# A change to a kernel

A Trainium2 kernel in raw Bass. Each change is traced through the code before it is run; then its result is given, and at the end why.

## The inputs

From the reference program:

~~~python
D_MODEL = 1024
BATCH = 1
SEQ = 256
DEPTH = 2
DEC_BATCH = 8
DEC_SEQ = 4
PAST_LEN = 2048
PAGE_SIZE = 128
N_A_LAYERS = DEPTH // 2
N_B_LAYERS = DEPTH - N_A_LAYERS
N_DENSE = (DEPTH + 1) // 2
N_MOE = DEPTH // 2
CONV_CH = D_MODEL
CONV_W = 31
HEAD_DIM = 64
N_HEADS = D_MODEL // HEAD_DIM
N_KV_HEADS = 4
GROUP = N_HEADS // N_KV_HEADS
WINDOW = 128
BLOCK = WINDOW
NUM_BUCKETS = 32
MAX_DISTANCE = 128
D_FF = 2816
N_EXPERTS = 8
TOP_K = 2
D_FF_EXPERT = 3584
EPS = 1e-6
kernel_name = 'yoco_conformer_swa_sink_moe_step'
_drawn_inputs = setup_inputs
def setup_inputs(seed: int = 0) -> dict:
    key = jax.random.key(seed)
    ks = iter(jax.random.split(key, 40))
    def nrm(shape, scale):
        return jax.random.normal(next(ks), shape, jnp.float32) * scale
    def gain(shape):
        return 1.0 + nrm(shape, 0.02)
    HD = N_HEADS * HEAD_DIM
    return {
        'x_prompt': nrm((BATCH, SEQ, D_MODEL), 1.0),
        'x_sample': nrm((DEC_BATCH, DEC_SEQ, D_MODEL), 1.0),
        'state_conv': nrm((N_A_LAYERS, DEC_BATCH, CONV_W - 1, CONV_CH), 0.5),
        'cache_k_win': nrm((DEC_BATCH, WINDOW, N_KV_HEADS, HEAD_DIM), 1.0),
        'cache_v_win': nrm((DEC_BATCH, WINDOW, N_KV_HEADS, HEAD_DIM), 1.0),
        'g_conv_norm': gain((N_A_LAYERS, D_MODEL)),
        'w_pw1': nrm((N_A_LAYERS, D_MODEL, 2 * CONV_CH), D_MODEL ** -0.5),
        'b_pw1': nrm((N_A_LAYERS, 2 * CONV_CH), 0.02),
        'w_dw': nrm((N_A_LAYERS, CONV_W, CONV_CH), CONV_W ** -0.5),
        'b_dw': nrm((N_A_LAYERS, CONV_CH), 0.02),
        'g_ln': gain((N_A_LAYERS, CONV_CH)),
        'b_ln': nrm((N_A_LAYERS, CONV_CH), 0.02),
        'w_pw2': nrm((N_A_LAYERS, CONV_CH, D_MODEL), CONV_CH ** -0.5),
        'b_pw2': nrm((N_A_LAYERS, D_MODEL), 0.02),
        'g_kv_norm': gain((D_MODEL,)),
        'w_kv': nrm((D_MODEL, 2 * N_KV_HEADS * HEAD_DIM), D_MODEL ** -0.5),
        'g_k_norm': gain((HEAD_DIM,)),
        'g_attn_norm': gain((N_B_LAYERS, D_MODEL)),
        'w_q': nrm((N_B_LAYERS, D_MODEL, HD), D_MODEL ** -0.5),
        'g_q_norm': gain((N_B_LAYERS, HEAD_DIM)),
        'sinks': nrm((N_B_LAYERS, N_HEADS), 1.0),
        'w_o': nrm((N_B_LAYERS, HD, D_MODEL), HD ** -0.5),
        'rel_bias': nrm((NUM_BUCKETS, N_HEADS), 0.5),
        'g_ffn_norm': gain((N_DENSE, D_MODEL)),
        'w_gate': nrm((N_DENSE, D_MODEL, D_FF), D_MODEL ** -0.5),
        'w_up': nrm((N_DENSE, D_MODEL, D_FF), D_MODEL ** -0.5),
        'w_down': nrm((N_DENSE, D_FF, D_MODEL), D_FF ** -0.5),
        'g_moe_norm': gain((N_MOE, D_MODEL)),
        'w_router': nrm((N_MOE, D_MODEL, N_EXPERTS), D_MODEL ** -0.5),
        'w_e_gate': nrm((N_MOE, N_EXPERTS, D_MODEL, D_FF_EXPERT), D_MODEL ** -0.5),
        'w_e_up': nrm((N_MOE, N_EXPERTS, D_MODEL, D_FF_EXPERT), D_MODEL ** -0.5),
        'w_e_down': nrm((N_MOE, N_EXPERTS, D_FF_EXPERT, D_MODEL), D_FF_EXPERT ** -0.5),
    }
def setup_inputs(seed=0):
    import zlib
    import numpy as np
    out = dict(_drawn_inputs(seed))
    spreads = {}
    factors = {'g_kv_norm': 8.09,
     'g_attn_norm': 27.073,
     'g_q_norm': 35.761,
     'sinks': 18.446,
     'g_ffn_norm': 3.633,
     'b_ln': 2.754,
     'g_moe_norm': 8.0}
    for name, (base, spread) in spreads.items():
        noise = np.random.default_rng([zlib.crc32(name.encode()), seed]).standard_normal(out[name].shape)
        drawn = base * np.exp(spread * noise) if base else spread * noise
        out[name] = __import__('jax').numpy.asarray(drawn.astype(out[name].dtype))
    for name, factor in factors.items():
        out[name] = (out[name] * factor).astype(out[name].dtype)
    return out
~~~

## The kernel

This version passes the check below. Parts that the changes do not touch are left out, as marked.

~~~python
from contextlib import ExitStack
import numpy as np
import concourse.bass as bass
from concourse import mybir
F32 = mybir.dt.float32
F32R = mybir.dt.float32r
I32 = mybir.dt.int32
ALU = mybir.AluOpType
ACT = mybir.ActivationFunctionType
AX = mybir.AxisListType
P = 128
D = 1024
KT_D = D // P
SEQ, NB, DS = 256, 8, 4
NS = NB * DS
T = SEQ + NS
TT = [(0, 128), (128, 128), (256, NS)]
CW = 31
HD, NH, NKV, GR = 64, 16, 4, 4
WIN = 128
FF, FE, NE, TOP_K = 2816, 3584, 8, 2
FT = FF // P
FH = FT // 2
EPS = 1e-6
MASKED = -1e30
UNIT = 2048
BPU = UNIT // P
CH = 256
NCH = FE // CH
UPE = 3 * NCH
LAND, RING = 6, 4
RAW = 4
SLOTS = 128
PASSES = -(-T // SLOTS)
GATES_AT = KT_D + 2
NOT_HERE = 4096.0
PE_CONV = 3
POOL_CONV = 1
DVE_CONV = KT_D - PE_CONV
TAPS_BETWEEN = 6
TAPS = 8
GROUPS = [range(a, min(a + TAPS, CW)) for a in range(0, CW, TAPS)]
DOWN_UNITS = -(-KT_D * FH // BPU)
U_PW1 = 0
U_PW2 = U_PW1 + KT_D
U_GU = [U_PW2 + KT_D // 2, 0]
U_DOWN = [U_GU[0] + FH, 0]
U_GU[1] = U_DOWN[0] + DOWN_UNITS
U_DOWN[1] = U_GU[1] + FH
U_K = U_DOWN[1] + DOWN_UNITS
U_V = U_K + 1
U_Q = U_V + 1
U_O = U_Q + KT_D // 2
DENSE = U_O + KT_D // 2
DOWN_LAST = KT_D * FH - BPU * (DOWN_UNITS - 1)
VEC = {}
# ... lines 57 to 62 left out
NVEC = _at
CON = {}
# ... lines 65 to 69 left out
NCON = _at
NREL = 33
RLEN = 384
def build(nc, io):
    with ExitStack() as ctx:
        def sb(name, shape, dt=F32, stack=ctx):
            return stack.enter_context(nc.sbuf_tensor(name, shape, dt))
        def sem(name):
            return ctx.enter_context(nc.semaphore(name))
        bank = [ctx.enter_context(nc.psum_tensor(f"bank{i}", [P, 512], F32)) for i in range(8)]
        STAT, MEAN = bank[7], bank[6]
# ... lines 81 to 83 left out
        X = sb("X", [P, KT_D, T])
# ... lines 85 to 93 left out
        def phase(*tensors):
            phases[0] += 1
            with ExitStack() as stack:
                return [sb(f"{n}_{phases[0]}", s, dt, stack) for n, s, dt in tensors]
# ... lines 98 to 117 left out
        QZ = raw_flat[:, 0:16 * 64].rearrange("p (n b r) -> p n b r", n=2, b=NB)
# ... lines 119 to 122 left out
        pTn = stats[:].rearrange("p a t -> p (a t)")[0:NS, 0:512]
        moe = [("d_hi0", [P, UNIT], F32R), ("d_hi1", [P, UNIT], F32R),
               ("d_lo0", [P, UNIT], F32R), ("d_lo1", [P, UNIT], F32R),
               ("H_tok", [P, 3, D], F32), ("pick", [P, 3, SLOTS], F32), ("PG", [P, 3, SLOTS], F32),
               ("PT", [SLOTS, T], F32), ("slot_of", [P, 3, PASSES * NE + 1], F32),
               ("gate_of", [P, 3, PASSES * NE + 1], F32), ("lg", [P, 6, 3, NE], F32), ("rt", [P, 3], F32),
               ("cmp", [P, 2, 3, NE, NE], F32), ("top", [P, 16], F32), ("trips", [1, 2], I32)]
        (d_hi0, d_hi1, d_lo0, d_lo1, H_tok, pick, PG, PT, slot_of, gate_of, lg, rt, cmp_, top, trips,
         xe_hi, xe_lo, silu_g, he, heT_hi, heT_lo, oe) = phase(
            *moe, ("xe_hi", [P, D], F32R), ("xe_lo", [P, D], F32R), ("silu_g", [P, CH], F32),
            ("he", [SLOTS, CH], F32), ("heT_hi", [P, CH], F32R), ("heT_lo", [P, CH], F32R),
            ("oe", [SLOTS, D], F32))
        Hm = phase(*moe, ("Hm", [P, KT_D, T], F32))[-1]
        d_hi, d_lo = [d_hi0, d_hi1], [d_lo0, d_lo1]
        def v(name, k=0, n=1):
            a = VEC[name][0] + k
            return vec[:, a:a + n]
        def c(name):
            return con[:, CON[name][0]:CON[name][1]]
        ident = c("ident")
# ... lines 143 to 149 left out
        d_used = sem("d_used")
# ... lines 151 to 180 left out
        hm_ready, lg_done, lg_ready, htok_done, htok_ready, ex_ready, sel_ready, pos_done, route_ready = (
            sem(n) for n in ("hm_ready", "lg_done", "lg_ready", "htok_done", "htok_ready", "ex_ready",
                             "sel_ready", "pos_done", "route_ready"))
        PG_ready = sem("PG_ready")
        P_ready, gathered, xe_hi_ready, xe_ready, PT_done, PT_ready = (
            sem(n) for n in ("P_ready", "gathered", "xe_hi_ready", "xe_ready", "PT_done", "PT_ready"))
        esilu_ready, he_ready, heT_done, heT_hi_ready, heT_ready = (
            sem(n) for n in ("esilu_ready", "he_ready", "heT_done", "heT_hi_ready", "heT_ready"))
        oe_ready, y_done, y_added = (
            sem(n) for n in ("oe_ready", "y_done", "y_added"))
        stored, conv_stored, kv_stored = sem("stored"), sem("conv_stored"), sem("kv_stored")
        STEPS = [(0, 0), (0, 1), (1, 0), (1, 1), None, (2, 0), (2, 1), (3, 0), (3, 1)]
        TURNS = [0]
# ... lines 194 to 196 left out
        OUT_STEPS = [i for i, _step in enumerate(STEPS) if _step is None or _step[0] % 2 == 1]
        FIRST_UNITS = [(0, 0), (0, 1), (1, 0), (1, 1)]
        def sample_out(rows, ng, i):
            return bank[6][rows, 256 * ng:256 * ng + 256].rearrange("p (b i g t) -> p i g b t", b=NB, i=2, g=GR)[:, i]
        def sample_rows(dst, rows, ng):
            return dst[rows, GR * ng:GR * ng + GR, SEQ:T].rearrange("p g (b t) -> p g b t", b=NB)
        def h_number(a, k):
            return KT_D * a + k if a < 3 else 3 * KT_D + 2 * k + (a - 3)
        def toeplitz(head, n_heads, rows, first, cols):
            per_head = P * RLEN
            return bass.AP(tensor=io["rel_rows"].tensor, offset=head * per_head + first,
                           ap=[[RLEN - 1, rows], [per_head, n_heads], [1, cols]])
        block = ctx.enter_context(nc.Block())
        @block.sync
        def _(sp):
            for i in range(4):
                sp.dma_start(X[:, 2 * i:2 * i + 2, :], io["x"][:, 2 * i:2 * i + 2, :]).then_inc(in_x[i], 16)
            for n in range(DENSE):
                if n >= LAND:
                    sp.wait_ge(split, n - LAND + 1)
                cols = UNIT
                if n in (U_DOWN[0] + DOWN_UNITS - 1, U_DOWN[1] + DOWN_UNITS - 1):
                    cols = DOWN_LAST * P
                sp.dma_start(land[n % LAND][:, 0:cols], io["w_dense"][n, :, 0:cols]).then_inc(landed[n % LAND], 16)
            def expert_pass(first_trip):
                with sp.Fori(0, NE) as e:
                    trip = sp.snap(first_trip + e)
                    for u in range(UPE):
                        ch, j = divmod(u, 3)
                        if u < LAND:
                            sp.wait_ge(split, DENSE - LAND + 1 + u)
                        if j < 2:
                            sp.wait_ge(split, trip * (2 * NCH) + (DENSE + 2 * (ch - 2) + j + 1))
                        else:
                            sp.wait_ge(d_split, trip * NCH + (ch + 1))
                        slot = (DENSE + u) % LAND
                        sp.dma_start(land[slot][:], io["w_expert"][bass.ds(e, 1), u, :, :].rearrange(
                            "a p n -> (a p) n")).then_inc(landed[slot], 16)
            expert_pass(0)
            sp.wait_ge(route_ready, 1)
            passes = sp.value_load(trips[0:1, 0:1], min_val=1, max_val=PASSES)
            with sp.If(passes > 1):
                with sp.Fori(1, passes) as p:
                    expert_pass(p * NE)
            n_trips = sp.value_load(trips[0:1, 1:2], min_val=NE, max_val=PASSES * NE)
            for half in range(2):
                sp.wait_ge(y_added, n_trips * KT_D + 4 * (half + 1))
                sp.dma_start(io["y"][:, 4 * half:4 * half + 4, :], X[:, 4 * half:4 * half + 4, :]).then_inc(stored, 16)
            sp.wait_ge(stored, 32)
            sp.wait_ge(conv_stored, 32)
            sp.wait_ge(kv_stored, 80)
        @block.tensor
        def _(pe):
            def mm3(out, w, x, start, stop):
                pe.matmul(out, w[0], x[0], start=start, stop=False)
                pe.matmul(out, w[0], x[1], start=False, stop=False)
                return pe.matmul(out, w[1], x[0], start=False, stop=stop)
            def wblock(n, i):
                a, b = i * P, (i + 1) * P
                return w_hi[n % RING][:, a:b], w_lo[n % RING][:, a:b]
            def H(k, a=0, b=T):
                return H_hi[:, k, a:b], H_lo[:, k, a:b]
            def G(k):
                return G_hi[:, k, :], G_lo[:, k, :]
            def wait_h(a, k):
                m = h_number(a, k)
                pe.wait_ge(h_ready[m % 2], m // 2 + 1)
            def mean_part(q, k):
                pe.wait_ge(sq_ready, KT_D * q + k + 1)
                pe.matmul(STAT[:, 0:T], c("mean_d"), sq[:, k % 2, :], start=(k == 0),
                          stop=(k == KT_D - 1)).then_inc(sq_summed, 1)
# ... lines 268 to 373 left out
            def head_mean(i):
                pe.wait_ge(kq_sq, i + 1)
                if i >= 2:
                    pe.wait_ge(kq_sd, i - 1)
                pe.matmul(bank[4 + i % 2][:, 0:T], c("mean_head"), sq[:, i % 2, :], start=True,
                          stop=True).then_inc(kq_ms, 1)
# ... lines 380 to 491 left out
            def route_sums(k):
                pe.wait_ge(sq_ready, KT_D * 4 + k + 1)
                pe.wait_ge(hm_ready, k + 1)
                if k == 0:
                    pe.wait_ge(PT_ready, 1)
                    pe.matmul(STAT[:, 0:32], ident, PT[:, 0:32], start=True, stop=False)
                for i, (t0, nt) in enumerate(TT):
                    last = pe.matmul(STAT[0:nt, i:i + 1], sq[:, k % 2, t0:t0 + nt], c("mean_d")[:, 0:1],
                                     start=False, stop=False)
                last.then_inc(sq_summed, 1)
                for i, (t0, nt) in enumerate(TT):
                    last = pe.matmul(STAT[0:nt, 8 + NE * i:8 + NE * i + NE], Hm[:, k, t0:t0 + nt], router[:, k, :],
                                     start=False, stop=False)
                if k == KT_D - 1:
                    pe.matmul(STAT[:, 0:32], ident, PT[:, 0:32], start=False, stop=True).then_inc(lg_done, 1)
            def to_tokens(k):
                if k >= 4:
                    pe.wait_ge(htok_ready, 3)
                for i, (t0, nt) in enumerate(TT):
                    last = pe.transpose(bank[4 + i][0:nt, P * (k % 4):P * (k % 4) + P], Hm[:, k, t0:t0 + nt], ident)
                if k % 4 == 3:
                    last.then_inc(htok_done, 1)
# ... lines 514 to 542 left out
                m = TT[j][1]
                last = pe.matmul(STAT[:, 64:64 + NE], c("ones")[0:m, :], sel[0:m, j, :], start=(j == 0), stop=(j == 2))
            last.then_inc(pos_done, 1)
            def gather(h):
                for k in range(4):
                    for j, (t0, nt) in enumerate(TT):
                        last = pe.matmul(bank[4 + h][:, P * k:P * k + P],
                                         H_tok[0:nt, j, (4 * h + k) * P:(4 * h + k + 1) * P],
                                         pick[0:nt, j, :], start=(j == 0), stop=(j == 2))
                last.then_inc(gathered, 1)
            def turn_gates():
                for j, (t0, nt) in enumerate(TT):
                    last = pe.transpose(bank[7][:, t0:t0 + nt], PG[0:nt, j, :], ident[0:nt, 0:nt])
                last.then_inc(PT_done, 1)
            pe.wait_ge(htok_ready, 6)
            pe.wait_ge(P_ready, 1)
            gather(0)
            gather(1)
            pe.wait_ge(route_ready, 1)
            n_trips = pe.value_load(trips[0:1, 1:2], min_val=NE, max_val=PASSES * NE)
            def back(trip, k, out=bank[7], banks=1):
                pe.wait_ge(oe_ready, trip * 2 + 2)
                pe.wait_ge(PT_ready, trip + 1)
                if k >= banks:
                    pe.wait_ge(y_added, trip * KT_D + (k - banks + 1))
                pe.matmul(out[:, 0:T], oe[:, P * k:P * k + P], PT[:, :], start=True, stop=True).then_inc(y_done, 1)
            with pe.Fori(0, n_trips) as trip:
                def gate_up(ch, h):
                    n = DENSE + 2 * ch + h
                    pe.wait_ge(split, trip * (2 * NCH) + n + 1)
                    for k in range(4):
                        kk = 4 * h + k
                        last = mm3(bank[ch % 2][:, :], (xe_hi[:, kk * P:kk * P + P], xe_lo[:, kk * P:kk * P + P]),
                                   (w_hi[n % RING][:, 512 * k:512 * k + 512], w_lo[n % RING][:, 512 * k:512 * k + 512]),
                                   kk == 0, kk == KT_D - 1)
                    last.then_inc(used, 1)
                def turn(ch):
                    pe.wait_ge(he_ready, trip * NCH + ch + 1)
                    for k in range(2):
                        last = pe.transpose(bank[6][:, P * k:P * k + P], he[:, P * k:P * k + P], ident)
                    last.then_inc(heT_done, 1)
                def down(ch):
                    pe.wait_ge(heT_ready, trip * NCH + ch + 1)
                    if ch == 0:
                        pe.wait_ge(oe_ready, trip * 2 + 2)
                    pe.wait_ge(d_split, trip * NCH + ch + 1 + 2)
                    for h in range(2):
                        for k in range(2):
                            a = D * k + 512 * h
                            last = mm3(bank[2 + h][:, :], (heT_hi[:, P * k:P * k + P], heT_lo[:, P * k:P * k + P]),
                                       (d_hi[ch % 2][:, a:a + 512], d_lo[ch % 2][:, a:a + 512]),
                                       ch == 0 and k == 0, ch == NCH - 1 and k == 1)
                    last.then_inc(d_used, 1)
                pe.wait_ge(xe_ready, trip * 2 + 1)
                gate_up(0, 0)
                pe.wait_ge(xe_ready, trip * 2 + 2)
                gate_up(0, 1)
                for ch in range(NCH):
# ... lines 601 to 603 left out
                        gate_up(ch + 1, 1)
                    else:
                        with pe.If(trip < n_trips - 1):
                            pe.wait_ge(P_ready, trip + 2)
                            gather(0)
                        turn(ch)
                        with pe.If(trip < n_trips - 1):
                            gather(1)
                    down(ch)
                    if 1 <= ch <= KT_D:
                        back(trip, ch - 1)
                    if ch == GATES_AT:
                        pe.wait_ge(PG_ready, trip + 1)
                        pe.wait_ge(y_added, trip * KT_D + KT_D)
                        turn_gates()
            for k in range(KT_D):
                back(n_trips, k, bank[4 + k % 4], 4)
        @block.scalar
        def _(act):
# ... lines 623 to 625 left out
            def hi_to(m):
                nonlocal n_hi
                while n_hi < min(m, DENSE):
                    n = n_hi
                    act.wait_ge(landed[n % LAND], 16 * (n // LAND + 1))
                    if n >= RING:
                        act.wait_ge(used, n - RING + 1)
                    cols = DOWN_LAST * P if n in (U_DOWN[0] + DOWN_UNITS - 1, U_DOWN[1] + DOWN_UNITS - 1) else UNIT
                    act.copy(w_hi[n % RING][:, 0:cols], land[n % LAND][:, 0:cols]).then_inc(hi_done, 1)
                    n_hi += 1
            def square(q, src, k):
                if KT_D * q + k >= 2:
                    act.wait_ge(sq_summed, KT_D * q + k - 1)
                act.activation(sq[:, k % 2, :], src[:, k, :], ACT.Square).then_inc(sq_ready, 1)
            def root(q):
                act.wait_ge(sq_summed, KT_D * (q + 1))
                act.activation(sd[:], STAT[:, 0:T], ACT.Sqrt, bias=c("eps")).then_inc(sd_ready, 1)
            def h_hi(a, k, dst):
                m = h_number(a, k)
                act.wait_ge(raw_ready, m + 1)
                act.copy(dst[:, k, :], raw[:, m % RAW, :]).then_inc(h_hi_ready, 1)
# ... lines 647 to 655 left out
            def tap(w):
                act.wait_ge(u_ready, 1)
                x, scale = Up[:, 0, w:w + SEQ], w_dw[:, 0, w:w + 1]
                if w == 0:
                    act.activation(C[:, 0, 0:SEQ], x, ACT.Identity, scale=scale, bias=v("b_dw", 0)).then_inc(tap_ready, 1)
                else:
                    if w > 4:
                        act.wait_ge(tap_added, w - 4)
                    act.activation(prod[:, w % 4, :], x, ACT.Identity, scale=scale).then_inc(tap_ready, 1)
# ... lines 665 to 727 left out
            def head_copy(i):
                act.wait_ge(kq_done, i + 1)
                act.copy(K[:, i, :] if i < 2 else Q[:, i - 2, :], bank[i if i < 2 else (i - 2) % 4][:, 0:T]).then_inc(kq_copied, 1)
            def head_square(i):
                src = K[:, i, :] if i < 2 else Q[:, i - 2, :]
                act.wait_ge(kq_scaled, i + 1)
                if i >= 2:
                    act.wait_ge(kq_ms, i - 1)
                act.activation(sq[:, i % 2, :], src, ACT.Square).then_inc(kq_sq, 1)
            def head_root(i):
                act.wait_ge(kq_ms, i + 1)
                if i >= 2:
                    act.wait_ge(kq_ready, i - 1)
                act.activation(raw[:, 2 + i % 2, :], bank[4 + i % 2][:, 0:T], ACT.Sqrt, bias=c("eps")).then_inc(kq_sd, 1)
# ... lines 742 to 799 left out
            for s in range(len(STEPS)):
# ... lines 801 to 816 left out
                if s == 0:
                    act.wait_ge(kq_ready, 2 + KT_D)
                    per_head = P * RLEN
                    for two in range(2):
                        for dst, first, cols in ((bias_c, P - 1, WIN), (bias_n, 2 * P - 1, DS)):
                            act.dma_start(dst[64 * two:64 * two + 64, :],
                                          bass.AP(tensor=io["rel_rows"].tensor, offset=first,
                                                  ap=[[per_head, NH], [RLEN - 1, DS], [1, cols]])).then_inc(in_bias_s, 16)
            o_hi(len(STEPS) - 1)
            def expert_hi(trip, ch, j):
                u = 3 * ch + j
                act.wait_ge(landed[(DENSE + u) % LAND], trip * (16 * UPE // LAND) + 16 * ((DENSE + u) // LAND + 1))
                if j < 2:
                    n = DENSE + 2 * ch + j
                    act.wait_ge(used, trip * (2 * NCH) + n - RING + 1)
                    act.copy(w_hi[n % RING][:], land[(DENSE + u) % LAND][:]).then_inc(hi_done, 1)
                else:
                    act.wait_ge(d_used, trip * NCH + ch + 1)
                    act.copy(d_hi[ch % 2][:], land[(DENSE + u) % LAND][:]).then_inc(d_hi_done, 1)
            def h_tok(h):
                if h == 0:
                    act.wait_ge(kv_stored, 80)
                act.wait_ge(htok_done, h + 1)
                for i, (t0, nt) in enumerate(TT):
                    act.copy(H_tok[0:nt, i, 512 * h:512 * h + 512], bank[4 + i][0:nt, :]).then_inc(htok_ready, 1)
            for k in range(KT_D):
                act.wait_ge(x_attn, k + 1)
                square(4, X, k)
                if k % 2 and k < KT_D - 1:
                    expert_hi(0, *FIRST_UNITS[k // 2])
                if k == 5:
                    h_tok(0)
            act.wait_ge(lg_done, 1)
            act.activation(rt[:], STAT[:, 0:3], ACT.Sqrt, bias=c("eps")).then_inc(sd_ready, 1)
            act.wait_ge(lg_ready, 1)
            act.activation(lg[:, 2], lg[:, 3], ACT.Exp).then_inc(ex_ready, 1)
            h_tok(1)
            expert_hi(0, *FIRST_UNITS[3])
            expert_hi(0, 0, 2)
            expert_hi(0, 1, 2)
            act.wait_ge(route_ready, 1)
            n_trips = act.value_load(trips[0:1, 1:2], min_val=NE, max_val=PASSES * NE)
            def xe_split(first, h):
                act.wait_ge(gathered, first + h + 1)
                act.copy(xe_hi[:, 512 * h:512 * h + 512], bank[4 + h][:, :]).then_inc(xe_hi_ready, 1)
            xe_split(0, 0)
            xe_split(0, 1)
            with act.Fori(0, n_trips) as trip:
                for ch in range(NCH):
                    act.wait_ge(used, trip * (2 * NCH) + DENSE + 2 * ch + 2)
                    act.activation(silu_g[:], bank[ch % 2][:, 0:CH], ACT.Silu).then_inc(esilu_ready, 1)
                    if ch == GATES_AT + 1:
                        act.wait_ge(PT_done, trip + 1)
# ... lines 870 to 876 left out
                    act.wait_ge(d_used, trip * NCH + ch + 2)
                    act.copy(heT_hi[:], bank[6][:, 0:CH]).then_inc(heT_hi_ready, 1)
                    if ch + 2 < NCH:
                        expert_hi(trip, ch + 2, 0)
# ... lines 881 to 885 left out
                    else:
                        with act.If(trip < n_trips - 1):
                            xe_split((trip + 1) * 2, 1)
                            expert_hi(trip, ch + 2, 0)
                            expert_hi(trip, NCH, 2)
                            expert_hi(trip, ch + 2, 1)
                act.wait_ge(d_used, trip * NCH + NCH + 2)
                act.copy(oe[:, 0:512], bank[2][:, :]).then_inc(oe_ready, 1)
                with act.If(trip < n_trips - 1):
                    expert_hi(trip, NCH + 1, 2)
        @block.vector
        def _(dve):
            count = [0]
            def seq(ins):
                count[0] += 1
                ins.then_inc(dve_seq, 1)
                dve.wait_ge(dve_seq, count[0])
            n_lo = 0
            def lo_to(m):
                nonlocal n_lo
                while n_lo < min(m, DENSE):
                    n = n_lo
                    cols = DOWN_LAST * P if n in (U_DOWN[0] + DOWN_UNITS - 1, U_DOWN[1] + DOWN_UNITS - 1) else UNIT
                    dve.wait_ge(hi_done, n + 1)
                    dve.tensor_tensor(w_lo[n % RING][:, 0:cols], land[n % LAND][:, 0:cols],
                                      w_hi[n % RING][:, 0:cols].bitcast(F32), ALU.subtract).then_inc(split, 1)
                    n_lo += 1
            def inverse_root(q):
                dve.wait_ge(sd_ready, q + 1)
                dve.reciprocal(rr[:], sd[:]).then_inc(rr_ready, 1)
                dve.wait_ge(rr_ready, q + 1)
            def h_lo_odd(a, k, hi, lo):
                m = h_number(a, k)
                dve.wait_ge(h_hi_ready, m + 1)
                dve.tensor_tensor(lo[:, k, :], raw[:, m % RAW, :], hi[:, k, :].bitcast(F32),
                                  ALU.subtract).then_inc(h_ready[1], 1)
            def gained(a, gain, k):
                m = h_number(a, k)
                dve.wait_ge(h_ready[m % 2], m // 2 - 1)
                dve.tensor_scalar(raw[:, m % RAW, :], X[:, k, :], v(gain, k), None, ALU.mult).then_inc(raw_ready, 1)
# ... lines 926 to 961 left out
            def sample_conv(j):
                out = C[:, j, SEQ:T]
                dve.wait_ge(win_ready, j + 1)
                seq(dve.tensor_reduce(out.rearrange("p (b t) -> p b t", b=NB), win[:], AX.X, ALU.add))
                dve.tensor_scalar(out, out, v("b_dw", j), None, ALU.add).then_inc(cs_ready, 1)
# ... lines 967 to 1057 left out
            def head_norm(i, out, gain):
                dve.wait_ge(kq_sd, i + 1)
                seq(dve.reciprocal(raw[:, i % 2, :], raw[:, 2 + i % 2, :]))
                dve.scalar_tensor_tensor(out=out, in0=out, scalar=gain, in1=raw[:, i % 2, :],
                                         op0=ALU.mult, op1=ALU.mult).then_inc(kq_ready, 1)
# ... lines 1063 to 1156 left out
            def expert_lo(trip, ch, j):
                n, slot = DENSE + 2 * ch + j, (DENSE + 3 * ch + j) % LAND
                dve.wait_ge(hi_done, trip * (2 * NCH) + n + 1)
                dve.tensor_tensor(w_lo[n % RING][:], land[slot][:], w_hi[n % RING][:].bitcast(F32),
                                  ALU.subtract).then_inc(split, 1)
            dve.wait_ge(kv_stored, 80)
            dve.memset(oe[:], 0.0).then_inc(oe_ready, 2)
            dve.memset(PT[:], 0.0).then_inc(PT_ready, 1)
            for d in range(KT_D):
                dve.wait_ge(wo_done, d + 1)
                dve.tensor_tensor(X[:, d, :], bank[d % 4][:, 0:T], X[:, d, :], ALU.add).then_inc(x_attn, 1)
                dve.wait_ge(x_attn, d + 1)
                dve.tensor_scalar(Hm[:, d, :], X[:, d, :], v("g_moe", d), None, ALU.mult).then_inc(hm_ready, 1)
                if d % 2 and d < KT_D - 1:
                    expert_lo(0, *FIRST_UNITS[d // 2])
            LG, SEL, EX, DIFF, TMP, COMB = (lg[:, i] for i in range(6))
            dve.wait_ge(sd_ready, 5)
            seq(dve.reciprocal(rt[:], rt[:]))
            dve.wait_ge(lg_done, 1)
            seq(dve.tensor_tensor(LG, STAT[:, 8:8 + 3 * NE].rearrange("p (i e) -> p i e", i=3),
                                  rt[:].unsqueeze(2).to_broadcast([P, 3, NE]), ALU.mult))
            seq(dve.tensor_reduce(top[:, 0:3], LG, AX.X, ALU.max))
            dve.tensor_tensor(DIFF, LG, top[:, 0:3].unsqueeze(2).to_broadcast([P, 3, NE]),
                              ALU.subtract).then_inc(lg_ready, 1)
            other = LG.unsqueeze(2).to_broadcast([P, 3, NE, NE])
            mine = LG.unsqueeze(3).to_broadcast([P, 3, NE, NE])
# ... lines 1183 to 1201 left out
                last = dve.tensor_scalar(slot_of[:, :, NE * p:NE * p + NE], TMP, -float(SLOTS * p), None, ALU.add)
            seq(last)
            def place(t):
                for i, (t0, nt) in enumerate(TT):
                    last = dve.tensor_scalar(pick[0:nt, i, :], c("iota")[0:nt, :], slot_of[0:nt, i, bass.ds(t, 1)],
                                             rt[0:nt, i:i + 1], ALU.is_equal, ALU.mult)
                last.then_inc(P_ready, 1)
                for i, (t0, nt) in enumerate(TT):
                    last = dve.tensor_scalar(PG[0:nt, i, :], c("iota")[0:nt, :], slot_of[0:nt, i, bass.ds(t, 1)],
                                             gate_of[0:nt, i, bass.ds(t, 1)], ALU.is_equal, ALU.mult)
                last.then_inc(PG_ready, 1)
            place(0)
            seq(dve.tensor_reduce(top[:, 8:9], STAT[:, 64:64 + NE], AX.X, ALU.max))
            seq(dve.tensor_scalar(top[:, 9:10], top[:, 8:9], SLOTS + 0.5, 1.0, ALU.is_gt, ALU.add))
            seq(dve.tensor_scalar(top[:, 10:11], top[:, 8:9], 2 * SLOTS + 0.5, None, ALU.is_gt))
            seq(dve.tensor_tensor(top[:, 11:12], top[:, 9:10], top[:, 10:11], ALU.add))
            seq(dve.tensor_scalar(top[:, 12:13], top[:, 11:12], float(NE), None, ALU.mult))
            dve.tensor_copy(trips[0:1, 0:2], top[0:1, 11:13]).then_inc(route_ready, 1)
            dve.wait_ge(route_ready, 1)
            n_trips = dve.value_load(trips[0:1, 1:2], min_val=NE, max_val=PASSES * NE)
            def xe_rest(first, h):
                dve.wait_ge(xe_hi_ready, first + h + 1)
                dve.tensor_tensor(xe_lo[:, 512 * h:512 * h + 512], bank[4 + h][:, :],
                                  xe_hi[:, 512 * h:512 * h + 512].bitcast(F32), ALU.subtract).then_inc(xe_ready, 1)
            def add_back(trip, k, src=bank[7]):
                dve.wait_ge(y_done, trip * KT_D + k + 1)
                dve.tensor_tensor(X[:, k, :], src[:, 0:T], X[:, k, :], ALU.add).then_inc(y_added, 1)
            expert_lo(0, *FIRST_UNITS[3])
            xe_rest(0, 0)
            xe_rest(0, 1)
            with dve.Fori(0, n_trips) as trip:
                for ch in range(NCH):
# ... lines 1234 to 1243 left out
                    dve.tensor_tensor(heT_lo[:], bank[6][:, 0:CH], heT_hi[:].bitcast(F32),
                                      ALU.subtract).then_inc(heT_ready, 1)
                    if ch + 2 < NCH:
                        expert_lo(trip, ch + 2, 0)
# ... lines 1248 to 1256 left out
                            expert_lo(trip, ch + 2, 1)
                    if 1 <= ch <= KT_D:
                        add_back(trip, ch - 1)
                dve.wait_ge(d_used, trip * NCH + NCH + 2)
                dve.tensor_copy(oe[:, 512:1024], bank[3][:, :]).then_inc(oe_ready, 1)
            for k in range(KT_D):
                add_back(n_trips, k, bank[4 + k % 4])
        @block.gpsimd
        def _(pool):
            def h_lo_even(a, tiles, hi, lo):
                for k in tiles:
                    pool.wait_ge(h_hi_ready, h_number(a, k) + 1)
                    pool.tensor_tensor(lo[:, k, :], raw[:, h_number(a, k) % RAW, :], hi[:, k, :].bitcast(F32),
                                       ALU.subtract).then_inc(h_ready[0], 1)
            def diagonals(m):
                for g, taps in enumerate(GROUPS):
                    if m >= 1:
                        pool.wait_ge(diag_used, len(GROUPS) * (m - 1) + g + 1)
                    pool.tensor_tensor(diag[:, g, 0:len(taps), :],
                                       ident.unsqueeze(1).to_broadcast([P, len(taps), P]),
                                       w_dw[:, DVE_CONV + m, taps[0]:taps[-1] + 1].unsqueeze(2).to_broadcast(
                                           [P, len(taps), P]), ALU.mult).then_inc(diag_ready, 1)
# ... lines 1279 to 1287 left out
            def add_tap(w):
                pool.wait_ge(tap_ready, w + 1)
                if w >= 2:
                    pool.wait_ge(tap_added, w - 1)
                out = C[:, 0, 0:SEQ]
                pool.tensor_tensor(out, out, prod[:, w % 4, :], ALU.add).then_inc(cg_ready if w == CW - 1 else tap_added, 1)
# ... lines 1294 to 1342 left out
            pool.dma_start(bass.AP(tensor=io["v_s"].tensor, offset=(WIN - DS) * 256,
                                   ap=[[WIN * 256, NB], [256, DS], [1, 256]]), V[0:NS, 2, :]).then_inc(kv_stored, 16)
            def expert_lo(trip, ch):
                slot = (DENSE + 3 * ch + 2) % LAND
                pool.wait_ge(d_hi_done, trip * NCH + ch + 1)
                pool.tensor_tensor(d_lo[ch % 2][:], land[slot][:], d_hi[ch % 2][:].bitcast(F32),
                                   ALU.subtract).then_inc(d_split, 1)
            pool.sem_inc(d_split, 2)
            expert_lo(0, 0)
            expert_lo(0, 1)
            pool.wait_ge(route_ready, 1)
            n_trips = pool.value_load(trips[0:1, 1:2], min_val=NE, max_val=PASSES * NE)
            with pool.Fori(0, n_trips) as trip:
                for ch in range(NCH):
                    if 2 <= ch + 1 < NCH:
                        expert_lo(trip, ch + 1)
                with pool.If(trip < n_trips - 1):
                    expert_lo(trip, NCH)
                    expert_lo(trip, NCH + 1)
def _t5_bucket(dist):
    n = np.maximum(dist, 0)
    exact = 16
    large = exact + (np.log(np.maximum(n, 1) / exact) / np.log(128 / exact) * (32 - exact)).astype(np.int32)
    return np.where(n < exact, n, np.minimum(large, 31)).astype(np.int32)
def _constants():
    con = np.zeros((P, NCON), np.float32)
    def put(name, a):
        lo, hi = CON[name]
        con[:, lo:hi] = a
# ... lines 1372 to 1389 left out
def _blocks(w):
    r, n = w.shape
    return w.reshape(r // P, P, n // P, P).transpose(0, 2, 1, 3)
def _layout(i):
    f = {k: np.asarray(a) for k, a in i.items()}
    ch = lambda a: a.reshape(KT_D, P).T
    x = np.concatenate([f["x_prompt"].reshape(SEQ, D), f["x_sample"].reshape(NS, D)])
    x = x.reshape(T, KT_D, P).transpose(2, 1, 0)
    parts = {
# ... lines 1399 to 1401 left out
        "g_moe": ch(f["g_moe_norm"]), "g_k": np.tile(f["g_k_norm"], 2)[:, None],
        "g_q": np.tile(f["g_q_norm"][0], 2)[:, None],
        "sink_row": np.tile(np.repeat(f["sinks"][0], DS), 2)[:, None],
        "sinks": np.tile(f["sinks"][0][None, :], (P, 1)),
# ... lines 1406 to 1445 left out
OUTS = {"y": [P, KT_D, T], "conv_p": [P, KT_D, CW - 1], "conv_s": [P, KT_D, NB, DS + CW - 1],
        "k_p": [P, 2, WIN], "k_s": [P, 2, NB, WIN + DS], "v_p": [WIN, 256], "v_s": [NB, WIN, 256]}
def kernel(**inputs):
# ... lines 1449 to 1452 left out
    io = {n[3:]: nc.dram_tensor(n, list(a.shape), F32, kind="ExternalInput").ap() for n, a in arrays.items()}
    for n, shape in OUTS.items():
        io[n] = nc.dram_tensor(f"out_{n}", shape, F32, kind="ExternalOutput").ap()
    io["rel_rows"] = nc.dram_tensor("rel_rows", [NH * P * RLEN], F32, kind="Internal").ap()
# ... lines 1457 to 1467 left out
~~~

## The check

Each version is built for the chip and then run in the instruction-level simulator with its race detector on. The run must end, and the outputs must be finite and agree with the reference within bounds. A version can fail by a data race, a semaphore race, a deadlock, NaN or inf, wrong values, a read of memory that it has not written, or a refusal by the build. The simulator fills memory that was never written with NaN and refuses most reads of bytes that still belong to an earlier tile.

## Change 1, to the kernel above

~~~diff
--- before.py
+++ after.py
@@ -123,16 +123,17 @@
         pTn = stats[:].rearrange("p a t -> p (a t)")[0:NS, 0:512]
         moe = [("d_hi0", [P, UNIT], F32R), ("d_hi1", [P, UNIT], F32R),
                ("d_lo0", [P, UNIT], F32R), ("d_lo1", [P, UNIT], F32R),
-               ("H_tok", [P, 3, D], F32), ("pick", [P, 3, SLOTS], F32), ("PG", [P, 3, SLOTS], F32),
-               ("PT", [SLOTS, T], F32), ("slot_of", [P, 3, PASSES * NE + 1], F32),
+               ("oe_hi", [SLOTS, D], F32R), ("oe_lo", [SLOTS, D], F32R), ("pick", [P, 3, SLOTS], F32),
+               ("PT", [SLOTS, T], F32R), ("tok", [P, 3, 2], F32), ("slot_row", [SLOTS, 1], I32),
+               ("slot_gate", [SLOTS, 1], F32), ("slot_of", [P, 3, PASSES * NE + 1], F32),
                ("gate_of", [P, 3, PASSES * NE + 1], F32), ("lg", [P, 6, 3, NE], F32), ("rt", [P, 3], F32),
                ("cmp", [P, 2, 3, NE, NE], F32), ("top", [P, 16], F32), ("trips", [1, 2], I32)]
-        (d_hi0, d_hi1, d_lo0, d_lo1, H_tok, pick, PG, PT, slot_of, gate_of, lg, rt, cmp_, top, trips,
-         xe_hi, xe_lo, silu_g, he, heT_hi, heT_lo, oe) = phase(
-            *moe, ("xe_hi", [P, D], F32R), ("xe_lo", [P, D], F32R), ("silu_g", [P, CH], F32),
-            ("he", [SLOTS, CH], F32), ("heT_hi", [P, CH], F32R), ("heT_lo", [P, CH], F32R),
-            ("oe", [SLOTS, D], F32))
-        Hm = phase(*moe, ("Hm", [P, KT_D, T], F32))[-1]
+        (d_hi0, d_hi1, d_lo0, d_lo1, oe_hi, oe_lo, pick, PT, tok, slot_row, slot_gate, slot_of, gate_of, lg, rt,
+         cmp_, top, trips, xe_hi, xe_lo, xt, silu_g, he, heT_hi, heT_lo) = phase(
+            *moe, ("xe_hi", [P, D], F32R), ("xe_lo", [P, D], F32R), ("xt", [SLOTS, D], F32),
+            ("silu_g", [P, CH], F32), ("he", [SLOTS, CH], F32), ("heT_hi", [P, CH], F32R), ("heT_lo", [P, CH], F32R))
+        Hm, H_tok, zero_row = phase(*moe, ("Hm", [P, KT_D, T], F32), ("H_tok", [P, 3, D], F32),
+                                    ("zero_row", [1, D], F32))[-3:]
         d_hi, d_lo = [d_hi0, d_hi1], [d_lo0, d_lo1]
         def v(name, k=0, n=1):
             a = VEC[name][0] + k
@@ -181,7 +182,9 @@
         hm_ready, lg_done, lg_ready, htok_done, htok_ready, ex_ready, sel_ready, pos_done, route_ready = (
             sem(n) for n in ("hm_ready", "lg_done", "lg_ready", "htok_done", "htok_ready", "ex_ready",
                              "sel_ready", "pos_done", "route_ready"))
-        PG_ready = sem("PG_ready")
+        h_stored, rt_inverse, htok_scaled, rows_placed, rows_ready, gates_ready, xt_ready, oe_hi_ready, zero_made, pick_zero = (
+            sem(n) for n in ("h_stored", "rt_inverse", "htok_scaled", "rows_placed", "rows_ready", "gates_ready",
+                             "xt_ready", "oe_hi_ready", "zero_made", "pick_zero"))
         P_ready, gathered, xe_hi_ready, xe_ready, PT_done, PT_ready = (
             sem(n) for n in ("P_ready", "gathered", "xe_hi_ready", "xe_ready", "PT_done", "PT_ready"))
         esilu_ready, he_ready, heT_done, heT_hi_ready, heT_ready = (
@@ -206,6 +209,7 @@
             per_head = P * RLEN
             return bass.AP(tensor=io["rel_rows"].tensor, offset=head * per_head + first,
                            ap=[[RLEN - 1, rows], [per_head, n_heads], [1, cols]])
+        h_rows = nc.dram_tensor("h_rows", [T + 1, D], F32, kind="Internal").ap()
         block = ctx.enter_context(nc.Block())
         @block.sync
         def _(sp):
@@ -493,8 +497,8 @@
                 pe.wait_ge(sq_ready, KT_D * 4 + k + 1)
                 pe.wait_ge(hm_ready, k + 1)
                 if k == 0:
-                    pe.wait_ge(PT_ready, 1)
-                    pe.matmul(STAT[:, 0:32], ident, PT[:, 0:32], start=True, stop=False)
+                    pe.wait_ge(pick_zero, 1)
+                    pe.matmul(STAT[:, 0:32], ident, pick[:, 0, 0:32], start=True, stop=False)
                 for i, (t0, nt) in enumerate(TT):
                     last = pe.matmul(STAT[0:nt, i:i + 1], sq[:, k % 2, t0:t0 + nt], c("mean_d")[:, 0:1],
                                      start=False, stop=False)
@@ -503,7 +507,7 @@
                     last = pe.matmul(STAT[0:nt, 8 + NE * i:8 + NE * i + NE], Hm[:, k, t0:t0 + nt], router[:, k, :],
                                      start=False, stop=False)
                 if k == KT_D - 1:
-                    pe.matmul(STAT[:, 0:32], ident, PT[:, 0:32], start=False, stop=True).then_inc(lg_done, 1)
+                    pe.matmul(STAT[:, 0:32], ident, pick[:, 0, 0:32], start=False, stop=True).then_inc(lg_done, 1)
             def to_tokens(k):
                 if k >= 4:
                     pe.wait_ge(htok_ready, 3)
@@ -543,21 +547,24 @@
                 m = TT[j][1]
                 last = pe.matmul(STAT[:, 64:64 + NE], c("ones")[0:m, :], sel[0:m, j, :], start=(j == 0), stop=(j == 2))
             last.then_inc(pos_done, 1)
-            def gather(h):
+            def gather(trip, h):
+                pe.wait_ge(xt_ready, 16 * (trip + 1))
                 for k in range(4):
-                    for j, (t0, nt) in enumerate(TT):
-                        last = pe.matmul(bank[4 + h][:, P * k:P * k + P],
-                                         H_tok[0:nt, j, (4 * h + k) * P:(4 * h + k + 1) * P],
-                                         pick[0:nt, j, :], start=(j == 0), stop=(j == 2))
+                    last = pe.transpose(bank[4 + h][:, P * k:P * k + P], xt[:, (4 * h + k) * P:(4 * h + k + 1) * P], ident)
                 last.then_inc(gathered, 1)
-            def turn_gates():
+            def slot_rows(out):
                 for j, (t0, nt) in enumerate(TT):
-                    last = pe.transpose(bank[7][:, t0:t0 + nt], PG[0:nt, j, :], ident[0:nt, 0:nt])
+                    last = pe.matmul(out[:, 0:2], pick[0:nt, j, :], tok[0:nt, j, :], start=(j == 0), stop=(j == 2))
+                last.then_inc(rows_placed, 1)
+            def turn_picks():
+                for j, (t0, nt) in enumerate(TT):
+                    last = pe.transpose(bank[7][:, t0:t0 + nt], pick[0:nt, j, :], ident[0:nt, 0:nt])
                 last.then_inc(PT_done, 1)
+            pe.wait_ge(P_ready, 1)
+            slot_rows(bank[6])
             pe.wait_ge(htok_ready, 6)
-            pe.wait_ge(P_ready, 1)
-            gather(0)
-            gather(1)
+            gather(0, 0)
+            gather(0, 1)
             pe.wait_ge(route_ready, 1)
             n_trips = pe.value_load(trips[0:1, 1:2], min_val=NE, max_val=PASSES * NE)
             def back(trip, k, out=bank[7], banks=1):
@@ -565,7 +572,10 @@
                 pe.wait_ge(PT_ready, trip + 1)
                 if k >= banks:
                     pe.wait_ge(y_added, trip * KT_D + (k - banks + 1))
-                pe.matmul(out[:, 0:T], oe[:, P * k:P * k + P], PT[:, :], start=True, stop=True).then_inc(y_done, 1)
+                if banks == 1 and k == 0:
+                    pe.wait_ge(gates_ready, trip + 1)
+                pe.matmul(out[:, 0:T], oe_hi[:, P * k:P * k + P], PT[:, :], start=True, stop=False)
+                pe.matmul(out[:, 0:T], oe_lo[:, P * k:P * k + P], PT[:, :], start=False, stop=True).then_inc(y_done, 1)
             with pe.Fori(0, n_trips) as trip:
                 def gate_up(ch, h):
                     n = DENSE + 2 * ch + h
@@ -604,18 +614,21 @@
                         gate_up(ch + 1, 1)
                     else:
                         with pe.If(trip < n_trips - 1):
-                            pe.wait_ge(P_ready, trip + 2)
-                            gather(0)
+                            gather(trip + 1, 0)
                         turn(ch)
                         with pe.If(trip < n_trips - 1):
-                            gather(1)
+                            gather(trip + 1, 1)
                     down(ch)
                     if 1 <= ch <= KT_D:
                         back(trip, ch - 1)
                     if ch == GATES_AT:
-                        pe.wait_ge(PG_ready, trip + 1)
                         pe.wait_ge(y_added, trip * KT_D + KT_D)
-                        turn_gates()
+                        turn_picks()
+                    if ch == GATES_AT + 1:
+                        with pe.If(trip < n_trips - 1):
+                            pe.wait_ge(P_ready, trip + 2)
+                            pe.wait_ge(PT_ready, trip + 2)
+                            slot_rows(bank[7])
             for k in range(KT_D):
                 back(n_trips, k, bank[4 + k % 4], 4)
         @block.scalar
@@ -837,8 +850,14 @@
                 if h == 0:
                     act.wait_ge(kv_stored, 80)
                 act.wait_ge(htok_done, h + 1)
+                if h == 1:
+                    act.wait_ge(rt_inverse, 1)
                 for i, (t0, nt) in enumerate(TT):
-                    act.copy(H_tok[0:nt, i, 512 * h:512 * h + 512], bank[4 + i][0:nt, :]).then_inc(htok_ready, 1)
+                    if h == 0:
+                        act.copy(H_tok[0:nt, i, 0:512], bank[4 + i][0:nt, :]).then_inc(htok_ready, 1)
+                    else:
+                        act.activation(H_tok[0:nt, i, 512:1024], bank[4 + i][0:nt, :], ACT.Identity,
+                                       scale=rt[0:nt, i:i + 1]).then_inc(htok_ready, 1)
             for k in range(KT_D):
                 act.wait_ge(x_attn, k + 1)
                 square(4, X, k)
@@ -851,6 +870,10 @@
             act.wait_ge(lg_ready, 1)
             act.activation(lg[:, 2], lg[:, 3], ACT.Exp).then_inc(ex_ready, 1)
             h_tok(1)
+            act.wait_ge(htok_scaled, 3)
+            act.wait_ge(htok_ready, 6)
+            for i, (t0, nt) in enumerate(TT):
+                act.dma_start(h_rows[t0:t0 + nt, :], H_tok[0:nt, i, :]).then_inc(h_stored, 16)
             expert_hi(0, *FIRST_UNITS[3])
             expert_hi(0, 0, 2)
             expert_hi(0, 1, 2)
@@ -890,7 +913,10 @@
                             expert_hi(trip, NCH, 2)
                             expert_hi(trip, ch + 2, 1)
                 act.wait_ge(d_used, trip * NCH + NCH + 2)
-                act.copy(oe[:, 0:512], bank[2][:, :]).then_inc(oe_ready, 1)
+                act.wait_ge(gates_ready, trip + 1)
+                for h in range(2):
+                    act.activation(oe_hi[:, 512 * h:512 * h + 512], bank[2 + h][:, :], ACT.Identity,
+                                   scale=slot_gate[:, 0:1]).then_inc(oe_hi_ready, 1)
                 with act.If(trip < n_trips - 1):
                     expert_hi(trip, NCH + 1, 2)
         @block.vector
@@ -1160,8 +1186,14 @@
                 dve.tensor_tensor(w_lo[n % RING][:], land[slot][:], w_hi[n % RING][:].bitcast(F32),
                                   ALU.subtract).then_inc(split, 1)
             dve.wait_ge(kv_stored, 80)
-            dve.memset(oe[:], 0.0).then_inc(oe_ready, 2)
-            dve.memset(PT[:], 0.0).then_inc(PT_ready, 1)
+            dve.memset(oe_hi[:].bitcast(F32), 0.0).then_inc(oe_ready, 1)
+            dve.memset(oe_lo[:].bitcast(F32), 0.0).then_inc(oe_ready, 1)
+            dve.memset(pick[:], 0.0).then_inc(pick_zero, 1)
+            dve.memset(PT[:].bitcast(F32), 0.0).then_inc(PT_ready, 1)
+            dve.memset(zero_row[:], 0.0).then_inc(zero_made, 1)
+            seq(dve.tensor_reduce(top[:, 13:14], c("before"), AX.X, ALU.add))
+            for i, (t0, nt) in enumerate(TT):
+                dve.tensor_scalar(tok[:, i, 0:1], top[:, 13:14], float(T - t0 - (P - 1)), None, ALU.add)
             for d in range(KT_D):
                 dve.wait_ge(wo_done, d + 1)
                 dve.tensor_tensor(X[:, d, :], bank[d % 4][:, 0:T], X[:, d, :], ALU.add).then_inc(x_attn, 1)
@@ -1171,7 +1203,8 @@
                     expert_lo(0, *FIRST_UNITS[d // 2])
             LG, SEL, EX, DIFF, TMP, COMB = (lg[:, i] for i in range(6))
             dve.wait_ge(sd_ready, 5)
-            seq(dve.reciprocal(rt[:], rt[:]))
+            dve.reciprocal(rt[:], rt[:]).then_inc(rt_inverse, 1)
+            dve.wait_ge(rt_inverse, 1)
             dve.wait_ge(lg_done, 1)
             seq(dve.tensor_tensor(LG, STAT[:, 8:8 + 3 * NE].rearrange("p (i e) -> p i e", i=3),
                                   rt[:].unsqueeze(2).to_broadcast([P, 3, NE]), ALU.mult))
@@ -1202,15 +1235,17 @@
                 last = dve.tensor_scalar(slot_of[:, :, NE * p:NE * p + NE], TMP, -float(SLOTS * p), None, ALU.add)
             seq(last)
             def place(t):
+                dve.tensor_copy(tok[:, :, 1:2], gate_of[:, :, bass.ds(t, 1)])
                 for i, (t0, nt) in enumerate(TT):
                     last = dve.tensor_scalar(pick[0:nt, i, :], c("iota")[0:nt, :], slot_of[0:nt, i, bass.ds(t, 1)],
-                                             rt[0:nt, i:i + 1], ALU.is_equal, ALU.mult)
+                                             None, ALU.is_equal)
                 last.then_inc(P_ready, 1)
-                for i, (t0, nt) in enumerate(TT):
-                    last = dve.tensor_scalar(PG[0:nt, i, :], c("iota")[0:nt, :], slot_of[0:nt, i, bass.ds(t, 1)],
-                                             gate_of[0:nt, i, bass.ds(t, 1)], ALU.is_equal, ALU.mult)
-                last.then_inc(PG_ready, 1)
+            def slot_row_of(n, src):
+                dve.wait_ge(rows_placed, n)
+                dve.tensor_scalar(slot_row[:], src[:, 0:1], -1.0, float(T), ALU.mult, ALU.add).then_inc(rows_ready, 1)
             place(0)
+            slot_row_of(1, bank[6])
+            dve.tensor_copy(slot_gate[:], bank[6][:, 1:2]).then_inc(gates_ready, 1)
             seq(dve.tensor_reduce(top[:, 8:9], STAT[:, 64:64 + NE], AX.X, ALU.max))
             seq(dve.tensor_scalar(top[:, 9:10], top[:, 8:9], SLOTS + 0.5, 1.0, ALU.is_gt, ALU.add))
             seq(dve.tensor_scalar(top[:, 10:11], top[:, 8:9], 2 * SLOTS + 0.5, None, ALU.is_gt))
@@ -1257,8 +1292,17 @@
                             expert_lo(trip, ch + 2, 1)
                     if 1 <= ch <= KT_D:
                         add_back(trip, ch - 1)
-                dve.wait_ge(d_used, trip * NCH + NCH + 2)
-                dve.tensor_copy(oe[:, 512:1024], bank[3][:, :]).then_inc(oe_ready, 1)
+                    if ch == GATES_AT + 2:
+                        with dve.If(trip < n_trips - 1):
+                            slot_row_of(trip + 2, bank[7])
+                for h in range(2):
+                    dve.wait_ge(oe_hi_ready, trip * 2 + h + 1)
+                    dve.scalar_tensor_tensor(out=oe_lo[:, 512 * h:512 * h + 512], in0=bank[2 + h][:, :],
+                                             scalar=slot_gate[:, 0:1], in1=oe_hi[:, 512 * h:512 * h + 512].bitcast(F32),
+                                             op0=ALU.mult, op1=ALU.subtract).then_inc(oe_ready, 1)
+                with dve.If(trip < n_trips - 1):
+                    dve.wait_ge(oe_ready, trip * 2 + 4)
+                    dve.tensor_copy(slot_gate[:], bank[7][:, 1:2]).then_inc(gates_ready, 1)
             for k in range(KT_D):
                 add_back(n_trips, k, bank[4 + k % 4])
         @block.gpsimd
@@ -1347,7 +1391,20 @@
                 pool.wait_ge(d_hi_done, trip * NCH + ch + 1)
                 pool.tensor_tensor(d_lo[ch % 2][:], land[slot][:], d_hi[ch % 2][:].bitcast(F32),
                                    ALU.subtract).then_inc(d_split, 1)
+            def gather_rows(trip):
+                pool.wait_ge(rows_ready, trip + 1)
+                pool.indirect_dma_start(xt[:], None, h_rows[:, :],
+                                        bass.IndirectOffsetOnAxis(ap=slot_row[:, 0:1], axis=0)).then_inc(xt_ready, 16)
+            pool.wait_ge(zero_made, 1)
+            pool.dma_start(h_rows[T:T + 1, :], zero_row[:]).then_inc(h_stored, 16)
+            pool.wait_ge(rt_inverse, 1)
+            for i, (t0, nt) in enumerate(TT):
+                pool.wait_ge(htok_ready, i + 1)
+                pool.tensor_scalar(H_tok[0:nt, i, 0:512], H_tok[0:nt, i, 0:512], rt[0:nt, i:i + 1], None,
+                                   ALU.mult).then_inc(htok_scaled, 1)
             pool.sem_inc(d_split, 2)
+            pool.wait_ge(h_stored, 64)
+            gather_rows(0)
             expert_lo(0, 0)
             expert_lo(0, 1)
             pool.wait_ge(route_ready, 1)
@@ -1357,6 +1414,7 @@
                     if 2 <= ch + 1 < NCH:
                         expert_lo(trip, ch + 1)
                 with pool.If(trip < n_trips - 1):
+                    gather_rows(trip + 1)
                     expert_lo(trip, NCH)
                     expert_lo(trip, NCH + 1)
 def _t5_bucket(dist):
~~~

### Trace

1. The hunks in order.
- Allocation: `H_tok`, `PG` leave `moe`; `oe_hi`, `oe_lo`, `tok`, `slot_row`, `slot_gate` enter; `PT` becomes F32R; `xt` joins the expert phase; `H_tok` and `zero_row` join the phase of `Hm`.
- Semaphores: `PG_ready` goes; ten names are added. DRAM `h_rows` [289, 1024] is added.
- PE: `route_sums` takes zeros from `pick`; `gather` transposes `xt` into banks 4 and 5; `slot_rows` writes columns 0:2 of bank 6 at the start, of bank 7 in the loop; `turn_picks` replaces `turn_gates`; `back` uses two matmuls.
- ACT: `h_tok(1)` scales by `rt`, three stores go to `h_rows`, and both halves of `oe_hi` are scaled by `slot_gate`.
- DVE: new memsets, `tok`, `rt_inverse`, a smaller `place`, `slot_row_of`, `oe_lo`, `slot_gate`.
- Pool: zero row store, scaling of the first half of `H_tok`, indirect gathers.

2. Space. In bytes per partition after the common entries, the old larger phase had H_tok 12288 + PG 1536 + 16384 = 30208. The new larger one has 8192 + 32 + Hm 9216 + H_tok 12288 + zero_row 4096 = 33824. That adds 3616 before padding. Other phases are left out, so no total can be formed and no refusal is shown.

3. Does `xt` damage something alive? From the start of the variable part: xe_hi 0-4096, xe_lo 4096-8192, xt 8192-12288, silu_g 12288-13312. Hm is 0-9216 and H_tok 9216-21504. `gather_rows(0)` comes after `pool.wait_ge(h_stored, 64)`: three ACT stores and one zero row, all at full count. Those stores follow `htok_ready` 6, which follows `htok_done` 2, and ACT had passed `lg_done`. So Hm and H_tok have no reader left. `xe_hi` follows `gathered`, which follows `xt_ready`. Closed.

4. Are the indices right? `top[:, 13:14]` sums `c("before")`. Its definition is in left-out lines; if it is strict, the row sum is 127 - p. Then tok = 127 - p + 288 - t0 - 127 = 288 - (t0 + p). A filled slot gets 288 - token, and `slot_row_of` turns that into token; an empty slot gets row 288, the zero row. Index 288 is inside the 289 rows. The constant `-(P - 1)` fits the strict form.

5. Where does the gate go? Old: rt in `pick`, gate in `PG`. New: rt in `H_tok` (Pool first half, ACT second), `pick` is 0 or 1, and the gate scales `oe_hi` and `oe_lo`. Each factor appears once. `oe_hi`, `oe_lo` and `PT` are all F32R in `back`.

6. Initial zeros. `pick` is fully set before `pick_zero`, and `place(0)` overwrites it only after `dve.wait_ge(lg_done, 1)`, which the last reading matmul raises. `oe_ready` starts at 1 + 1 = 2, which meets `trip * 2 + 2` at trip 0. Closed.

7. The first `slot_rows`. PE runs:
`pe.wait_ge(P_ready, 1)`
`slot_rows(bank[6])`
`pe.wait_ge(htok_ready, 6)`
It writes bank 6, 128 partitions, columns 0:2. Who else uses bank 6 here? `to_tokens(k)` writes `bank[4 + i][0:nt, ...]` with i = 0, 1, 2, hence bank 6, partitions 0-31, for the sample tile. ACT reads it in `h_tok(1)`: `act.activation(H_tok[0:nt, i, 512:1024], bank[4 + i][0:nt, :], ...)`, with i = 2 raising `htok_ready` to 6. PE waits for that 6 only after the write.

8. Does `P_ready` 1 imply that ACT read? `place(0)` on DVE follows `sd_ready`, `lg_done`, `ex_ready` and `pos_done`. ACT raises `ex_ready` with the Exp, which stands before `h_tok(1)`. `pos_done` comes from PE and needs the selection, not `H_tok`. `rt_inverse` runs from DVE to ACT, so it delays ACT and gives DVE nothing back. The signal that ACT's read itself raises is `htok_ready`. The printed PE waits on it before this point are `pe.wait_ge(htok_ready, 3)` in `to_tokens`, met by `h_tok(0)`, whose three reads are an earlier half. Parts of PE and of DVE between are left out, but the printed wait for 6 stands after the new write, and nothing printed brings it earlier.

9. Is it a real conflict? The bytes overlap: partitions 0-31, columns 0:2 of bank 6. ACT may be reading the transposed rows for k = 4 while PE overwrites them. The Trainium skill's PSUM page says that a TensorE write and a ScalarE read on one bank and quadrant must be kept apart by a semaphore, and that the chip does not arbitrate. A late ACT would copy row values and gates in place of features for columns 512 and 513 of the sample tokens. The old code waited for 6 before any write to banks 4 and 5, and left bank 6 alone until `turn(0)`.

10. The loop's `slot_rows(bank[7])`, trip 0. At ch 10 PE waits `y_added` 8 and turns picks into bank 7. At ch 11 ACT takes PT (left-out lines), and PE waits `P_ready` 2 and `PT_ready` 2 before writing bank 7. DVE reads column 0 at ch 12 after `rows_placed` 2, and column 1 at the trip's end. `back(1, 0)` waits `gates_ready` 2 before it reuses the bank. In the last trip the Ifs skip `slot_rows(bank[7])` and DVE's two reads. The exact place of `place(trip + 1)` is left out. Closed as far as printed.

11. Pool at ch 13. Could `gather_rows(1)` starve the loader? Pool has done d_lo for chunks 2 to 13, so `d_split` stands at 2 + 14 = 16; SP's next-trip units u = 2 and u = 5 need 15 and 16. PE needs `xt_ready` 32, which needs `rows_ready` 2 from DVE at ch 12, which needs PE's ch 11. No cycle is seen.

12. `slot_row` and `xt` reuse. DVE rewrites `slot_row` after `rows_placed` 2, and PE had passed `xt_ready` 16 before that, so the first indirect DMA is complete. PE's transposes of `xt` precede `rows_placed` 2 in program order, and matmuls complete in order. Closed.

13. `oe` reuse, trip 0. ACT writes `oe_hi` after `d_used` 16, raised by `down(13)`, after all backs of the trip. DVE reads banks 2 and 3 only after the matching `oe_hi_ready`, so ACT and DVE are never in one bank together. `down(0)` of the next trip waits `oe_ready` 4. `slot_gate` is rewritten after both of its readers. Closed.

14. Weighing. Address reuse, gate algebra and loop handshakes hold. The fault is the first `slot_rows(bank[6])`, which no printed wait orders after ACT's read of bank 6 in `h_tok(1)`. A race detector working on ordering meets it during routing, before the first trip, even when timing favours ACT. What could undo this is an unseen wait in the left-out routing lines. Space and the constant `before` are smaller doubts. The forecast is a data race on bank 6.

Verdict before the run: it fails with a data race (chance of passing: 24 in 100).

### Result

The version deadlocked.

~~~text
DeadlockException: Deadlock detected!
simulate(): machine quiescent with 17 timeline(s) still parked — deadlock:
  Core 0: PL waits for DVE, DVE waits for ACT, ACT waits for SP, SP waits for PL.
  The program has branches, so an instruction said to be still to come may never run.
  Core 0: PL is stuck at I-8593 (EventSemaphore, just before kernel.py:1403): rt_inverse (Sem199) is 0 and must be >= 1. DVE I-7891 (Reci
~~~

## Trying a fix

Pool, `PL`, waits for `rt_inverse` 1, raised by DVE's reciprocal after `sd_ready` 5. ACT raises that only after `expert_hi(0, *FIRST_UNITS[2])`, unit (1, 0), u = 3. SP loads in order: at u = 2 it waits for `d_split` 0 * NCH + 0 + 1 = 1, so u = 3 never lands. The change put Pool's new waits before `pool.sem_inc(d_split, 2)`, the only source of counts 1 and 2 here. This closes the message's cycle.

The two credits depend on none of the new work, so they can precede `zero_made` and `rt_inverse`.

Separately, step 9's printed hazard on bank 6 remains: the wait for `htok_ready` 6 must precede `slot_rows(bank[6])`.

~~~diff
--- before.py
+++ after.py
@@ -561,7 +561,7 @@
                     last = pe.transpose(bank[7][:, t0:t0 + nt], pick[0:nt, j, :], ident[0:nt, 0:nt])
                 last.then_inc(PT_done, 1)
+            pe.wait_ge(htok_ready, 6)
             pe.wait_ge(P_ready, 1)
             slot_rows(bank[6])
-            pe.wait_ge(htok_ready, 6)
             gather(0, 0)
             gather(0, 1)
@@ -1396,4 +1396,5 @@
                 pool.indirect_dma_start(xt[:], None, h_rows[:, :],
                                         bass.IndirectOffsetOnAxis(ap=slot_row[:, 0:1], axis=0)).then_inc(xt_ready, 16)
+            pool.sem_inc(d_split, 2)
             pool.wait_ge(zero_made, 1)
             pool.dma_start(h_rows[T:T + 1, :], zero_row[:]).then_inc(h_stored, 16)
@@ -1403,5 +1404,4 @@
                 pool.tensor_scalar(H_tok[0:nt, i, 0:512], H_tok[0:nt, i, 0:512], rt[0:nt, i:i + 1], None,
                                    ALU.mult).then_inc(htok_scaled, 1)
-            pool.sem_inc(d_split, 2)
             pool.wait_ge(h_stored, 64)
             gather_rows(0)
~~~

The credits let SP load u = 2 to 5, so ACT can reach the square root and DVE the reciprocal. SP's u = 8 needs count 3, which `expert_lo(0, 0)` supplies after the first gather. Waiting for `htok_ready` 6 adds no cycle, since ACT's second half needs only `htok_done` 2 and `rt_inverse`. The remaining risk is reuse: `oe_hi`, `pick` and `zero_row` are cleared early over bytes whose former users are left out, and the place of `place(trip + 1)` is unseen. Chance of passing: 62 in 100.

The patched version stopped with an error in the simulator.

~~~text
RuntimeError: Attempt to update semaphore #198 h_stored but it's being used by a software dma
~~~

### A second try, on top of the first

The first fault is gone: the new error concerns `h_stored`, and ACT's updates of it stand after `rt_inverse`, where the first run was stuck. The bank 6 order is not yet shown. The message names semaphore 198, `h_stored`, as in use by a software DMA. Pool's `pool.dma_start(h_rows[T:T + 1, :], zero_row[:])` is that DMA, since Pool generates descriptors in software. The change gave its semaphore also to ACT's three hardware DMAs, so 16 + 3 * 16 = 64 mixed both kinds.

The repair needs one semaphore per kind: `zero_stored` at 16 for Pool, `h_stored` at 48 for ACT, both awaited before `gather_rows(0)`. The other printed semaphore added for a software DMA, `xt_ready`, has only Pool's gathers.

~~~diff
--- before.py
+++ after.py
@@ -186,4 +186,5 @@
             sem(n) for n in ("h_stored", "rt_inverse", "htok_scaled", "rows_placed", "rows_ready", "gates_ready",
                              "xt_ready", "oe_hi_ready", "zero_made", "pick_zero"))
+        zero_stored = sem("zero_stored")
         P_ready, gathered, xe_hi_ready, xe_ready, PT_done, PT_ready = (
             sem(n) for n in ("P_ready", "gathered", "xe_hi_ready", "xe_ready", "PT_done", "PT_ready"))
@@ -1398,5 +1399,5 @@
             pool.sem_inc(d_split, 2)
             pool.wait_ge(zero_made, 1)
-            pool.dma_start(h_rows[T:T + 1, :], zero_row[:]).then_inc(h_stored, 16)
+            pool.dma_start(h_rows[T:T + 1, :], zero_row[:]).then_inc(zero_stored, 16)
             pool.wait_ge(rt_inverse, 1)
             for i, (t0, nt) in enumerate(TT):
@@ -1404,5 +1405,6 @@
                 pool.tensor_scalar(H_tok[0:nt, i, 0:512], H_tok[0:nt, i, 0:512], rt[0:nt, i:i + 1], None,
                                    ALU.mult).then_inc(htok_scaled, 1)
-            pool.wait_ge(h_stored, 64)
+            pool.wait_ge(zero_stored, 16)
+            pool.wait_ge(h_stored, 48)
             gather_rows(0)
             expert_lo(0, 0)
~~~

No semaphore is now shared between Pool's and ACT's DMAs, and the full counts 16 and 48 still put all 289 rows of `h_rows` before the first gather. The new wait adds no cycle, because the zero row needs only `zero_made`. One more semaphore is needed; the names seen so far are numbered 198 and 199 of 256. Everything after the stores is still unrun: the indirect gather, the loop's `slot_rows` and the left-out `place` could hide another fault. Chance of passing: 70 in 100.

The patched version passed the check.

The pass confirms that the deadlock is gone and that a semaphore for each kind of DMA is accepted (not run on a chip). Both are cured. The bank 6 order was never tested alone; it gives up the overlap of `slot_rows` with `h_tok(1)`. ACT could instead store the zero row after `zero_made`, keeping `h_stored` at 64.

"needs only `htok_done` 2 and `rt_inverse`" is false: ACT also passes `act.wait_ge(lg_ready, 1)` first.

## Why change 1 failed

The rule, from the code, is that a wait cannot be met when every increment that could meet it follows, in stream order, a wait that depends on it. The later increments in `expert_lo` stood behind the same wait. In the first kernel no printed routing wait stood ahead of the credit. A chip would hang too (not run): the debugging page of the Trainium skill gives unsatisfiable semaphore waits as a cause of hangs.

The second fault has its own rule, which the simulator enforced: a semaphore that counts Pool's software DMAs takes no updates from ACT's hardware DMAs. The first kernel has no `h_stored`, so the question did not arise. No run shows what a chip would do with the shared semaphore; its count of 64 needs all four stores.

The trace in hindsight. Step 11 asked whether Pool could starve the loader, but only for the end of a trip: "`d_split` stands at 2 + 14 = 16". It took the initial 2 as already given and never asked when `pool.sem_inc(d_split, 2)` runs. Step 3 followed Pool's new startup only for memory lifetimes, and it added "three ACT stores and one zero row" into one count without asking whether Pool's software DMA may share a semaphore with ACT's stores.

Step 14 ranked the bank 6 race first, and its forecast that a race detector meets it during routing was false for this version. Steps 7 to 9 describe an ordering gap that the printed code supports, since PE's wait for `htok_ready` 6 stands after the write. No run showed it: the failing version stopped before that write, and the patched version has the wait ahead of it. In the patched version DVE's slot reads precede `xe_rest`, whose `xe_ready` gates `gate_up(0, 0)`, so the later writes of bank 6 by `turn(0)` come after them.

To carry over. When new waits are put in front of an existing semaphore credit, find the first wait that needs that credit and follow its stream forward to see whether the new waits depend on it, at startup as well as inside the loop. When several DMAs share a semaphore, check also which engine issues each.
